# A change to a kernel

A Trainium2 kernel in raw Bass. Each change is traced through the code before it is run; then its result is given, and at the end why.

## The inputs

From the reference program:

~~~python
D_MODEL = 1024
BATCH = 1
SEQ = 512
DEPTH = 1
HGRN_KDIM = 128
HGRN_VDIM = 128
HGRN_HEADS = D_MODEL // HGRN_KDIM
HGRN_WIDTH = HGRN_HEADS * HGRN_KDIM
GLA_CHUNK = 64
SG_CHUNK = 128
SG_GROUP_CH = 128
SG_GROUPS = D_MODEL // SG_GROUP_CH
SG_WIDTH = SG_GROUPS * SG_GROUP_CH
IN_SPLITS = (HGRN_WIDTH, HGRN_WIDTH, HGRN_WIDTH, HGRN_WIDTH, HGRN_WIDTH,
             SG_WIDTH, SG_WIDTH, SG_WIDTH, D_MODEL, D_MODEL)
IN_WIDTH = 5 * HGRN_WIDTH + 3 * SG_WIDTH + 2 * D_MODEL
RMS_EPS = 1e-6
LN_EPS = 1e-5
LB_FLOOR = 1e-20
CHUNK = 64
MIX_WIDTH = D_MODEL
POOL_WIDTH = MIX_WIDTH // 2
POOL_WINDOWS = (2, 4, 8, 16)
POOL_GROUP = POOL_WIDTH // len(POOL_WINDOWS)
ATTN_HEADS = 8
HEAD_DIM = (MIX_WIDTH - POOL_WIDTH) // ATTN_HEADS
ATTN_WIDTH = ATTN_HEADS * HEAD_DIM
IDX_HEADS = 8
IDX_DIM = 64
TOPK_MAX = 256
Q_BLOCK = 128
ROPE_THETA = 10000.0
MEM_TOKENS = 256
MEM_HEADS = 4
MEM_HEAD_DIM = 128
MEM_WIDTH = MEM_HEADS * MEM_HEAD_DIM
N_GROUPS = 4
EXPERTS_PER_GROUP = 8
def setup_inputs(seed=0):
    out = dict(first_inputs(seed))
    for name, value in second_inputs(seed + 1).items():
        if name != "x":
            out[name + "_2"] = value
    return out
def setup_inputs(seed=0):
    import zlib
    import numpy as np
    out = dict(_drawn_inputs(seed))
    spreads = {}
    factors = {'ln_b': 3.783,
     'q_norm_2': 5.612,
     'k_norm_2': 4.76,
     'idx_k_norm_2': 3.475,
     'xattn_norm_2': 5.247,
     'mem_norm_2': 4.311,
     'xattn_q_norm_2': 5.267,
     'xattn_k_norm_2': 7.776,
     'router_group_b_2': 19.16,
     'router_expert_b_2': 35.247,
     'ffn_norm_2': 8.0}
    for name, (base, spread) in spreads.items():
        noise = np.random.default_rng([zlib.crc32(name.encode()), seed]).standard_normal(out[name].shape)
        drawn = base * np.exp(spread * noise) if base else spread * noise
        out[name] = __import__('jax').numpy.asarray(drawn.astype(out[name].dtype))
    for name, factor in factors.items():
        out[name] = (out[name] * factor).astype(out[name].dtype)
    return out
~~~

## The kernel

This version passes the check below. Parts that the changes do not touch are left out, as marked.

~~~python
from contextlib import ExitStack
import numpy as np
import concourse.bass as bass
from concourse import mybir
ALU = mybir.AluOpType
ACT = mybir.ActivationFunctionType
AX_X = mybir.AxisListType.X
F32 = mybir.dt.float32
I32 = mybir.dt.int32
P = 128
T = 512
D = 1024
# ... lines 13 to 25 left out
EXPERTS = 32
EPG = 8
CAP = 64
PAIRS = EXPERTS // 2
SLOT_ROUNDS = T // CAP
# ... lines 31 to 71 left out
    slot, before = UG_SLOT[unit]
# ... lines 73 to 75 left out
class Chain:
# ... lines 77 to 82 left out
    def restart(self):
        self.eng.wait_ge(self.sem, self.n)
        self.eng.sem_clear(self.sem)
        self.n = 0
# ... lines 87 to 226 left out
def gla_stage(core, yaT, vg, uT, gT):
# ... lines 228 to 230 left out
    with ExitStack() as ctx:
# ... lines 232 to 276 left out
        with nc.Block() as block:
# ... lines 278 to 456 left out
            def _(act):
# ... lines 458 to 476 left out
                chain.restart()
                for i in range(HEADS - 1):
# ... lines 479 to 500 left out
                    chain.restart()
# ... lines 502 to 625 left out
            def _(dve):
# ... lines 627 to 645 left out
                chain.restart()
# ... lines 647 to 649 left out
                chain.restart()
# ... lines 651 to 653 left out
                chain.restart()
                for i in range(1, HEADS - 1):
# ... lines 656 to 659 left out
                    chain.restart()
# ... lines 661 to 959 left out
def rope_stage(core, name, tiles, norm, dst, first, J, base=0, z=None, ahead=()):
    nc, dram, hT = core.nc, core.dram, core.hT
    turns = tiles // J
    with ExitStack() as ctx:
# ... lines 964 to 973 left out
        with nc.Block() as block:
            @block.sync
            def _(sp):
                if turns > 1:
                    with sp.Fori(0, turns - 1) as i:
                        for j in range(J):
                            src = w[bass.ds(sp.snap(i * J + (J + j)), 1)].rearrange("d p c -> p (d c)")
# ... lines 981 to 985 left out
            def _(pe):
                with pe.Fori(0, turns) as i:
# ... lines 988 to 1003 left out
            def _(act):
                chain = Chain(act, ach)
                if norm:
                    nc.scalar.preload_act_table_set(LN_EXP)
                    with act.Fori(0, turns) as i:
# ... lines 1009 to 1018 left out
                        chain.restart()
            @block.vector
            def _(dve):
# ... lines 1022 to 1024 left out
                with dve.Fori(0, turns) as i:
# ... lines 1026 to 1034 left out
                    for j in range(J):
                        o = flat(dst[:, bass.ds(dve.snap(i * J + (first + j)), 1)])
# ... lines 1037 to 1043 left out
                    chain.restart()
# ... lines 1045 to 1261 left out
def attention_stage(core, name, qT, kT, v, y, tiles, dh, scale, widths, bias):
# ... lines 1263 to 1267 left out
    with ExitStack() as ctx:
# ... lines 1269 to 1277 left out
        qk, s_done, nm_done, p_done, t_done, t_out, o_done, y_out, dch = (core.sem(name + n) for n in (
            "qk", "s_done", "negmax", "probs", "turned", "turned_out", "o_done", "y_out", "dve_chain"))
        with nc.Block() as block:
            @block.tensor
            def _(pe):
# ... lines 1283 to 1299 left out
                def values(i, u, vcol):
# ... lines 1301 to 1303 left out
                    pe.wait_ge(y_out, i * U + (u + 1))
# ... lines 1305 to 1308 left out
                with pe.Fori(0, tiles // E) as i:
                    vcol = [pe.snap(i * (E * P) + n * dh) for n in range(E * HH)]
# ... lines 1311 to 1319 left out
            def _(act):
# ... lines 1321 to 1333 left out
                with act.Fori(0, tiles // E) as i:
# ... lines 1335 to 1340 left out
            def _(dve):
# ... lines 1342 to 1354 left out
                def store(i, u, ycol):
# ... lines 1356 to 1358 left out
                    nc.vector.tensor_scalar(y[:, b, bass.ds(ycol[e * HH + hh], dh)], pO[:, u % 2, 0:dh], rc[:, u:u + 1], None,
                                            ALU.mult).then_inc(y_out, 1)
                for n, s in enumerate((p_done, t_done, t_out, o_done, y_out)):
                    chain(nc.vector.tensor_copy(core.spare[:, 1:2], core.spare[:, 0:1]))
                    dve.engine_nop().then_inc(s, 2)
                chain.restart()
                with dve.Fori(0, tiles // E) as i:
                    at = [dve.snap(i * E + e) for e in range(E)]
                    ycol = [dve.snap(i * (E * P) + n * dh) for n in range(E * HH)]
# ... lines 1368 to 1380 left out
                    chain.restart()
def sparse_attention_stage(core, qkT, v, bias, yT, first):
# ... lines 1383 to 1386 left out
    with ExitStack() as ctx:
# ... lines 1388 to 1396 left out
        s_done, nm_done, p_done, n_done, t_done, t_out, o_done, y_out, dch = (core.sem("sa_" + n) for n in (
            "scores", "negmax", "probs", "normed", "turned", "turned_out", "o_done", "y_out", "dve_chain"))
        with nc.Block() as block:
            @block.tensor
            def _(pe):
# ... lines 1402 to 1422 left out
                def values(t):
                    pe.wait_ge(t_out, 2 * NB * (t + 1))
                    if t >= 1:
                        pe.wait_ge(y_out, t)
# ... lines 1427 to 1466 left out
            def _(dve):
# ... lines 1468 to 1487 left out
                def store(t):
                    dve.wait_ge(o_done, t + 1)
                    nc.vector.tensor_copy(yT[:, first + t], pO[:]).then_inc(y_out, 1)
# ... lines 1491 to 1554 left out
def moe_front_stage(core, omT, x_rows, gate, most, ix, ixg, hg, hg_in):
# ... lines 1556 to 1558 left out
    UNITS_N = SLOT_ROUNDS * EXPERTS
    h_rows = core.hT[:].rearrange("p k t -> p (k t)").rearrange("p (n d) -> p n d", d=D)
    with ExitStack() as ctx:
# ... lines 1562 to 1566 left out
        before, iota = sb("before", [P, P]), sb("iota", [P, UNITS_N])
# ... lines 1568 to 1590 left out
        with nc.Block() as block:
# ... lines 1592 to 1607 left out
            def _(pe):
# ... lines 1609 to 1645 left out
                for j in range(2 * NB):
                    for x in range(2):
                        units = unit_id[:, j].rearrange("p (u x) -> p u x", x=2)[:, :, x]
                        last = nc.tensor.matmul(pL[CAP * x:CAP * x + CAP, 0:PAIRS], at_slot[:, j], units, start=(j == 0),
# ... lines 1650 to 1652 left out
                for j in range(2 * NB):
                    for x in range(2):
                        units = at_unit[:, j].rearrange("p (u x) -> p u x", x=2)[:, PAIRS:, x]
                        last = nc.tensor.matmul(pR[CAP * x:CAP * x + CAP, PAIRS:P], slot_id[:, j], units, start=(j == 0),
# ... lines 1657 to 1701 left out
            def _(dve):
                chain = Chain(dve, dch)
                def first_max(out, key, x, value, table, where, width):
                    chain(nc.vector.tensor_reduce(value, x, AX_X, ALU.max))
                    chain(nc.vector.tensor_tensor(key, x, value.unsqueeze(2).to_broadcast([P, NB, width]),
# ... lines 1707 to 1762 left out
                def equal(out, n, value):
                    return nc.vector.tensor_tensor(out, iota[:, 0:n].unsqueeze(1).to_broadcast([P, 2 * NB, n]),
                                                   value[:].unsqueeze(2).to_broadcast([P, 2 * NB, n]), ALU.is_equal)
# ... lines 1766 to 1772 left out
                chain(nc.vector.tensor_scalar(ix[:, 0:PAIRS], pL[:, 0:PAIRS], 2.0 * T, None, ALU.add))
                nc.vector.tensor_scalar(ixg[:, 0:PAIRS], ix[:, 0:PAIRS], 1, None, ALU.arith_shift_right).then_inc(ix_ready, 1)
                equal(at_unit, UNITS_N, unit)
                chain(with_id(slot_id[:], at_slot[:], CAP))
                dve.engine_nop().then_inc(spread2, 1)
                dve.wait_ge(expo, 2)
                chain(nc.vector.tensor_reduce(m[:, 3], gx[:], AX_X, ALU.add))
                nc.vector.tensor_tensor(m[:, 5], m[:, 2], m[:, 1], ALU.subtract).then_inc(expo, 1)
                chain(nc.vector.tensor_reduce(m[:, 6, 0:1], pC, AX_X, ALU.max))
                chain(nc.vector.tensor_copy(most[:], m[:, 6, 0:1]))
                dve.wait_ge(expo, 4)
                chain(nc.vector.scalar_tensor_tensor(out=m[:, 4], in0=m[:, 5], scalar=1.0, in1=m[:, 3], op0=ALU.add,
                                                     op1=ALU.mult))
                chain(nc.vector.reciprocal(gate[:, :, 0], m[:, 4]))
                chain(nc.vector.tensor_tensor(gate[:, :, 1], gate[:, :, 0], m[:, 5], ALU.mult))
                dve.wait_ge(listed2, 1)
                chain(nc.vector.tensor_scalar(ix[:, PAIRS:P], pR[:, PAIRS:P], 2.0 * T, None, ALU.add))
                nc.vector.tensor_scalar(ixg[:, PAIRS:P], ix[:, PAIRS:P], 1, None, ALU.arith_shift_right)
    for j in range(KT):
        core.w_n[j] += 16
def experts_stage(core, most, ix, ixg, hg, hg_in):
    nc, dram = core.nc, core.dram
    with ExitStack() as ctx:
        def sb(n, shape, dt=F32):
            return ctx.enter_context(nc.sbuf_tensor("ex_" + n, shape, dt))
        ixc = sb("ix", [P, 7], I32)
        hgT = sb("rowsT", [P, KT, P])
        sa, hid, hidT = sb("silu", [P, 2, FF]), sb("hidden", [P, 2, FF]), sb("hiddenT", [P, 2, FF])
        ys = sb("y", [P, 2, D])
        preset = sb("preset", [P, 16])
        pG = ctx.enter_context(nc.psum_tensor("ex_p_gu", [P, 2, 512], F32))
        pT = ctx.enter_context(nc.psum_tensor("ex_p_T", [P, 2, 512], F32))
        pH = ctx.enter_context(nc.psum_tensor("ex_p_H", [P, 512], F32))
        pY = ctx.enter_context(nc.psum_tensor("ex_p_Y", [P, 2, 512], F32))
        y_out, y_free = [core.sem("y_stored"), core.sem("y_stored")], core.sem("y_free")
        ix_ready, t_done, ta_out, tb_out, gu_done, silu_done, hid_done, th_done, hT_done, d_done, ya, yb = (
            core.sem(n) for n in ("ix_ready", "rows_turned", "turned_a", "turned_b", "gate_up", "silu", "hidden",
                                  "hidden_turned", "hiddenT", "down", "y_a", "y_b"))
        gw, dw = core.gu_in, core.dn_in
        gu = [[core.pair_gu(e, h) for h in range(2)] for e in range(2)]
        dn = [core.pair_dn(e) for e in range(2)]
        dch, ach = core.sem("dve_chain"), core.sem("act_chain")
        with nc.Block() as block:
            @block.sync
            def _(sp):
                def run(r):
                    first, n = r * PAIRS, PAIRS
                    if not isinstance(r, int):
                        sp.wait_ge(gu_done, first)
                        sp.wait_ge(d_done, first)
                        core.first_pairs(sp, None)
                    with sp.Fori(0, n // 2 - 1) as i:
                        for e in range(2):
                            gu_src, dn_src = core.pair_weights(i * 2 + (2 + e))
                            done = sp.snap(i * 2 + (first + e + 1))
                            sp.wait_ge(gu_done, done)
                            core.load_pair_gu(sp, e, gu_src)
                            sp.wait_ge(d_done, done)
                            core.load_pair_dn(sp, e, dn_src)
                run(0)
                with sp.If(sp.value_load(most[0:1, 0:1], min_val=0, max_val=T) > CAP):
                    with sp.Fori(1, SLOT_ROUNDS) as r:
                        run(r)
            @block.gpsimd
            def _(pool):
                def column(src, u):
                    return src[:, u:u + 1] if isinstance(u, int) else src[:, bass.ds(u, 1)]
                def gather(u, e):
                    pool.wait_ge(t_done, u + 1)
                    chain(nc.gpsimd.tensor_copy(ixc[:, e:e + 1], column(ixg, u)))
                    nc.gpsimd.indirect_dma_start(
                        out=hg[:, e, :], out_offset=None, in_=core.h_rows[:],
                        in_offset=bass.IndirectOffsetOnAxis(ap=ixc[:, e:e + 1], axis=0),
                        bounds_check=T - 1, oob_is_err=False).then_inc(hg_in[e], 16)
                def scatter(u, e):
                    own = ixc[:, 2 + e:3 + e]
                    chain(nc.gpsimd.tensor_copy(own, column(ix, u)))
                    pool.wait_ge(ya, u + 2)
                    nc.gpsimd.tensor_tensor(ixc[:, 4:5], own, own, ALU.add)
                    pool.wait_ge(yb, u + 2)
                    nc.gpsimd.tensor_tensor(ixc[:, 5:6], own, own, ALU.add)
# ... lines 1854 to 1880 stand in the diff
            def _(pe):
                def turn(u, e, seq):
                    pe.wait_ge(hg_in[e], seq)
                    pe.wait_ge(ta_out, u + 1)
                    pe.wait_ge(tb_out, u + 1)
                    for k in range(KT):
                        last = nc.tensor.transpose(pT[:, k // 4, (k % 4) * P:(k % 4 + 1) * P],
                                                   hg[:, e, k * P:(k + 1) * P], core.ident[:])
                    last.then_inc(t_done, 1)
                def gate_up(u, e, w):
                    pe.wait_ge(ta_out, u + 2)
                    pe.wait_ge(tb_out, u + 2)
                    pe.wait_ge(hid_done, u + 1)
                    for k in range(KT):
                        if k % 4 == 0:
                            pe.wait_ge(gw[e][k // 4], w)
                        for x in range(2):
                            rows = slice(CAP * x, CAP * x + CAP)
                            last = nc.tensor.matmul(pG[rows, e, :], hgT[:, k, rows], gu[e][k // 4][:, x, k % 4, :],
                                                    start=(k == 0), stop=(k == KT - 1))
                    last.then_inc(gu_done, 1)
                def turn_hidden(u, e):
                    pe.wait_ge(hid_done, u + 3)
                    pe.wait_ge(hT_done, u + 1)
                    for f in range(FF // P):
                        last = nc.tensor.transpose(pH[:, f * P:(f + 1) * P], hid[:, e, f * P:(f + 1) * P],
                                                   core.ident[:])
                    last.then_inc(th_done, 1)
                def down(u, e, w):
                    pe.wait_ge(dw[e], w)
                    pe.wait_ge(hT_done, u + 2)
                    pe.wait_ge(ya, u + 1)
                    pe.wait_ge(yb, u + 1)
                    for half in range(2):
                        for f in range(FF // P):
                            for x in range(2):
                                rows = slice(CAP * x, CAP * x + CAP)
                                last = nc.tensor.matmul(pY[rows, half, :], hidT[:, e, f * P + CAP * x:f * P + CAP * x + CAP],
                                                        dn[e][:, x, f, half * 512:half * 512 + 512], start=(f == 0),
                                                        stop=(f == FF // P - 1))
                    last.then_inc(d_done, 1)
                def run(r):
                    first, n = r * PAIRS, PAIRS
                    h = r * (PAIRS // 2)
                    gate_up(first, 0, 16 * (h + 1))
                    turn(first + 1, 1, 16 * (h + 1))
                    turn_hidden(first, 0)
                    with pe.Fori(0, n // 2 - 1) as i:
                        u = pe.snap(i * 2 + (first + 1))
                        w = pe.snap(i * 16 + 16 * (h + 1))
                        gate_up(u, 1, w)
                        turn(u + 1, 0, w + 16)
                        down(u - 1, 0, w)
                        turn_hidden(u, 1)
                        gate_up(u + 1, 0, w + 16)
                        turn(u + 2, 1, w + 16)
                        down(u, 1, w)
                        turn_hidden(u + 1, 0)
                    u, w = first + n - 1, 16 * (h + n // 2)
                    gate_up(u, 1, w)
                    turn(u + 1, 0, w + 16)
                    down(u - 1, 0, w)
                    turn_hidden(u, 1)
                    down(u, 1, w)
                turn(0, 0, 16)
                run(0)
                with pe.If(pe.value_load(most[0:1, 0:1], min_val=0, max_val=T) > CAP):
                    with pe.Fori(1, SLOT_ROUNDS) as r:
                        run(r)
            @block.scalar
            def _(act):
                def silu(u, e):
                    act.wait_ge(gu_done, u + 1)
                    act.wait_ge(hid_done, u + 1)
                    nc.scalar.activation(sa[:, e], pG[:, e, 0:FF], ACT.Silu).then_inc(silu_done, 1)
                def copy_y(u, e):
                    act.wait_ge(d_done, u + 1)
                    act.wait_ge(y_free, u + 1)
                    nc.scalar.copy(ys[:, e, 0:512], pY[:, 0, :]).then_inc(ya, 1)
                def run(r):
                    first, n = r * PAIRS, PAIRS
                    silu(first, 0)
                    with act.Fori(0, n // 2 - 1) as i:
                        u = act.snap(i * 2 + (first + 1))
# ... lines 1965 to 1973 left out
                with act.If(act.value_load(most[0:1, 0:1], min_val=0, max_val=T) > CAP):
                    with act.Fori(1, SLOT_ROUNDS) as r:
                        run(r)
            @block.vector
            def _(dve):
                chain = Chain(dve, dch)
                def copy_rows(u):
                    dve.wait_ge(t_done, u + 3)
                    if not (isinstance(u, int) and u == 0):
# ... lines 1983 to 1987 left out
                def hidden(u, e):
                    dve.wait_ge(silu_done, u + 1)
                    if not (isinstance(u, int) and u == 0):
# ... lines 1991 to 1995 left out
                def copy_y(u, e):
                    dve.wait_ge(d_done, u + 1)
                    dve.wait_ge(y_free, u + 1)
                    nc.vector.tensor_copy(ys[:, e, 512:1024], pY[:, 1, :]).then_inc(yb, 1)
                def run(r):
                    first, n = r * PAIRS, PAIRS
# ... lines 2002 to 2004 left out
                    with dve.Fori(0, n // 2 - 1) as i:
                        u = dve.snap(i * 2 + (first + 1))
# ... lines 2007 to 2020 left out
                for j, (s, n) in enumerate(((ta_out, 1), (tb_out, 1), (t_done, 2), (hid_done, 2), (hT_done, 1), (ya, 1),
                                            (yb, 1), (y_free, 2))):
# ... lines 2023 to 2025 left out
                with dve.If(dve.value_load(most[0:1, 0:1], min_val=0, max_val=T) > CAP):
                    with dve.Fori(1, SLOT_ROUNDS) as r:
# ... lines 2028 to 2150 left out
def layout(inputs):
# ... lines 2152 to 2180 left out
    arr["w_gu"] = np.ascontiguousarray(gu.reshape(PAIRS, 2, 2, KT // 2, P, 2 * FF).transpose(0, 4, 2, 1, 3, 5)).reshape(
        PAIRS, P, 2, -1)
    arr["w_dn"] = np.ascontiguousarray(dw.reshape(PAIRS, 2, FF // P, P, D).transpose(0, 3, 1, 2, 4)).reshape(PAIRS, P, -1)
# ... lines 2184 to 2195 left out
def shape_constants():
# ... lines 2197 to 2226 left out
    extra["moe_iota"] = np.ascontiguousarray(np.broadcast_to(np.arange(SLOT_ROUNDS * EXPERTS, dtype=np.float32),
                                                             (P, SLOT_ROUNDS * EXPERTS)))
# ... lines 2229 to 2241 left out
~~~

## The check

Each version is built for the chip and then run in the instruction-level simulator with its race detector on. The run must end, and the outputs must be finite and agree with the reference within bounds. A version can fail by a data race, a semaphore race, a deadlock, NaN or inf, wrong values, a read of memory that it has not written, or a refusal by the build. The simulator fills memory that was never written with NaN and refuses most reads of bytes that still belong to an earlier tile.

## Change 1, to the kernel above

~~~diff
--- before.py
+++ after.py
@@ -1854,27 +1854,44 @@
                     nc.gpsimd.indirect_dma_start(
                         out=core.Y[:], out_offset=bass.IndirectOffsetOnAxis(ap=ixc[:, 2 + e:3 + e], axis=0),
                         in_=ys[:, e, :], in_offset=None, bounds_check=2 * T - 1, oob_is_err=False).then_inc(y_out[e], 16)
+                def y_is_out(e, value):
+                    pool.wait_ge(y_out[e], value)
+                    nc.gpsimd.tensor_tensor(ixc[:, 6:7], ixc[:, 2 + e:3 + e], ixc[:, 2 + e:3 + e], ALU.add).then_inc(y_free, 1)
                 def run(r):
                     first, n = r * PAIRS, PAIRS
-                    with pool.Fori(0, n // 2) as i:
-                        for e in range(2):
-                            u = pool.snap(i * 2 + (first + e))
-                            gather(u + 3, 1 - e)
-                            scatter(u, e)
-                            pool.wait_ge(y_out[e], i * 16 + 16 * (r * (n // 2) + 1))
-                            nc.gpsimd.tensor_tensor(ixc[:, 6:7], ixc[:, 2 + e:3 + e], ixc[:, 2 + e:3 + e],
-                                                    ALU.add).then_inc(y_free, 1)
+                    h = r * (n // 2)
+                    gather(first + 3, 1)
+                    scatter(first, 0)
+                    if not isinstance(r, int):
+                        y_is_out(1, h * 16)
+                    chain.restart()
+                    with pool.Fori(0, n // 2 - 1) as i:
+                        u = pool.snap(i * 2 + (first + 1))
+                        out = pool.snap(i * 16 + 16 * (h + 1))
+                        gather(u + 3, 0)
+                        scatter(u, 1)
+                        y_is_out(0, out)
+                        gather(u + 4, 1)
+                        scatter(u + 1, 0)
+                        y_is_out(1, out)
                         chain.restart()
+                    u = first + n - 1
+                    gather(u + 3, 0)
+                    scatter(u, 1)
+                    y_is_out(0, (h + n // 2) * 16)
+                    chain.restart()
                 chain = Chain(pool, ix_ready)
                 gather(1, 1)
                 gather(2, 0)
                 chain.restart()
                 run(0)
+                pool.wait_ge(y_out[1], 16 * (PAIRS // 2))
                 for e in range(2):
                     pool.wait_ge(hg_in[e], 16 * (PAIRS // 2 + 2 - e))
                 with pool.If(pool.value_load(most[0:1, 0:1], min_val=0, max_val=T) > CAP):
                     with pool.Fori(1, SLOT_ROUNDS) as r:
                         run(r)
+                    pool.wait_ge(y_out[1], 16 * (SLOT_ROUNDS * PAIRS // 2))
                     for e in range(2):
                         pool.wait_ge(hg_in[e], 16 * (SLOT_ROUNDS * PAIRS // 2 + 2 - e))
             @block.tensor
~~~

### Trace

1. The single hunk, in diff order:
- New helper `y_is_out(e, value)`: waits `y_out[e]`, then a Pool add into `ixc[:, 6:7]`, increment on `y_free`.
- `run`: the loop over pairs becomes a prologue (gather, scatter, optional `y_is_out(1, h * 16)`, restart), a loop of `n // 2 - 1` trips, and an epilogue.
- After `run(0)`: a new wait on `y_out[1]` at 128.
- After the overflow rounds: a new wait on `y_out[1]` at 16 * 64 = 1024.
Touched: `ixc`, `hg`, `ys`, `core.Y`, and the semaphores `y_out`, `y_free`, `ix_ready` (the chain).

2. Which units are gathered? Before, u = 0..15 gave `gather(3)` to `gather(18)`. After: the prologue gives 3. Trips i = 0..6 have u = 1, 3, ..., 13 and give 4,5 / 6,7 / ... / 16,17. The epilogue, u = 15, gives 18. Even units use slot 0 and odd units slot 1, as before. Round r = 1 starts at 19. The last round ends at 112 + 18 = 130, the same last column as before. With the early gathers, slot 0 receives units 0, 2, ..., 130, which is 66, and slot 1 receives 1, ..., 129, which is 65. These match `16 * (SLOT_ROUNDS * PAIRS // 2 + 2 - e)`.

3. Which units are scattered? 0 in the prologue, then 1,2 / 3,4 / ... / 13,14, then 15. All sixteen appear once, with slot equal to parity.

4. Do the `y_out` thresholds match? In trip 0 with h = 0, `out` = 16: `y_is_out(0, 16)` covers unit 0 and `y_is_out(1, 16)` covers unit 1. In trip 3, `out` = 64: slot 0 has units 0, 2, 4, 6 and slot 1 has 1, 3, 5, 7. In trip 6, `out` = 112: units 12 and 13. The epilogue waits slot 0 at 128, unit 14. Unit 15 is met by `pool.wait_ge(y_out[1], 16 * (PAIRS // 2))` = 128. Round 1 has h = 8, so `y_is_out(1, h * 16)` also asks for 128, and its trip 0 asks for 144, units 16 and 17. All counts are right.

5. Can a different scatter's partial increments satisfy a wait? The Trainium skill's DMA page warns of two DMAs in flight on one semaphore. On slot 0, unit 2 is scattered only after `y_is_out(0, 16)`. On slot 1, unit 3 is scattered after `y_is_out(1, 16)`, and unit 17 after the prologue's `y_is_out(1, 128)`. Two scatters can now be in flight, but on different semaphores. No threshold can be met by the wrong increments.

6. Is an index column overwritten under a live scatter? `scatter(u, e)` rewrites `ixc[:, 2 + e:3 + e]`, last read by the scatter of u - 2. Unit 2 writes column 2 after Pool waited for unit 0; unit 3 writes column 3 after unit 1. Unit 16 writes column 2 after the epilogue's wait for unit 14. The dummy add in `y_is_out` also reads that column, but a gather's `chain(...)` copy lies between it and the next rewrite: in trip 0, `y_is_out(0)`, `gather(5, 1)`, `scatter(2, 0)`. The `chain(...)` wait on that copy, a later Pool instruction than the add, comes before the rewrite. Column 6 has one writer engine, and the `chain(...)` waits of a gather and a scatter lie between its successive writes. Nothing remains here.

7. Is `ixc[:, e:e + 1]` free when a gather rewrites it? `gather(u, e)` waits `t_done >= u + 1`. With the preset of 2 this means the turn of u - 2 is complete, and `turn` waited on `hg_in[e]` for that gather. The same wait frees `hg[:, e, :]`.

8. Is `ys` released at the right time? `copy_y(u, e)` waits `y_free >= u + 1`. With preset 2, that needs u - 1 releases, units 0 to u - 2 in order. The new order of releases is 0, 1, 2, ..., 14, then 15 at the next round's start. Unit 2 needs 3 and gets it from unit 0. Unit 16 needs 17 = 2 + 15, units 0..14. Unit 17 needs 18, from the round prologue. No release comes before its scatter's completion, so an early overwrite is excluded.

9. Does the later release close a cycle? Pool holds `free(u-1)` behind `gather(u+3)` and `scatter(u)`. `scatter(u)` needs both copies of unit u, and those need `free(u-2)`, already given. `gather(u+3)` needs `turn(u+1)`, which PE places before `down(u-1)`. The copy waiting on `free(u-1)` is that of u + 1, and it needs `down(u+1)`, later than that turn in PE order. Concretely: unit 0's release follows `gather(4)` (turn 2) and `scatter(1)` (`y_free` 2, preset); the first copy that needs it is `copy_y(2)`. The copy order on ACT and DVE is left out, but a copy of u + 1 placed before the row copies that `turn(u+1)` needs would already wait on a later `down`.

10. The round boundary: with r = 1, `gather(19, 1)` needs turn 17, issued in PE's round prologue, and `scatter(16)` needs `copy_y(16)`, whose `y_free` 17 is present after unit 14. Then unit 15 is released and `copy_y(17)` may go. If no overflow round runs, unit 15's release never arrives, but the last copy, unit 15, waits only for 16. No wait is left hanging.

11. Chain counts: each `gather` and `scatter` uses the chain once. The restart before the inner loop sets `n` to 0, the body ends with a restart, and the epilogue also restarts before the outer loop repeats. Every trip sees the same chain values. The call body of `Chain` is left out.

12. Do the two scatters now in flight race in DRAM? Before, each scatter was waited for before the next. Now `scatter(1, 1)` is issued while unit 0 may still be writing, and both name `out=core.Y[:]`. Queue order does not help: the Trainium skill's DMA page says two DMAs through one engine are not ordered. The rows decide. `ix` is a matmul of one-hot selections plus `2.0 * T`; an empty slot gives 2T = 1024, dropped by `bounds_check=2 * T - 1`. A filled slot carries the id of one token-choice pair, each with a single unit and slot, so rows are distinct. The code building those one-hots is partly left out. On real bytes there is no overlap. Whether a detector charges the whole tensor to an indirect write is not shown; this stays as a risk.

13. Is everything in `Y` before the stage ends? `y_out[0]` is waited at (h + 8) * 16 in the epilogue and `y_out[1]` by the new final waits, in both the one-round and eight-round paths.

14. Operands: the helper's add is the old one, on SBUF, legal for Pool. `first + 3` and `first + n - 1` enter `bass.ds` as expressions; `u + 3` already did so unsnapped. In `run(0)` the prologue's and epilogue's column indices are integers and take the plain slice. No tensor grows.

15. Weighing: counts, buffer releases, index columns and chain all close. The riskiest new access is the second scatter into `core.Y` beside the first, closed by distinct pair rows and `bounds_check=2 * T - 1` dropping empty slots. The only plausible failure is a data race reported on `Y`. A pass is the forecast.

Verdict before the run: it passes the check (chance of passing: 71 in 100).

### Result

The version passed the check. It also gave the right result on a Trainium2 chip.

## Why change 1 passed

A near version deadlocked:

~~~text
DeadlockException: Deadlock detected!
simulate(): machine quiescent with 5 timeline(s) still parked — deadlock:
  Core 0: PL waits for an instruction of its own.
  The program has branches, so an instruction said to be still to come may never run.
  Core 0: PL is stuck at I-7855 (RegisterMove, just before kernel.py:1843): ix_ready_191 (Sem157) is 1 and must be >= 3. PL I-7846 (TensorCopy, kernel.py:1842) adds 1 on each pass of its loop, and PL is stuck in that loop at I-7855; 13 more instructions would add to it.
[cut]
~~~

From that version to this one:

~~~diff
--- before.py
+++ after.py
@@ -1865,4 +1865,5 @@
                     if not isinstance(r, int):
                         y_is_out(1, h * 16)
+                    chain.restart()
                     with pool.Fori(0, n // 2 - 1) as i:
                         u = pool.snap(i * 2 + (first + 1))
~~~

The change could most easily have broken at the entry to the inner loop on Pool. The new prologue `gather(first + 3, 1)` and `scatter(first, 0)` makes two chain steps before `pool.Fori(0, n // 2 - 1)`. The chain's targets are fixed when the program is built, while `restart` does `self.eng.sem_clear(self.sem)` and `self.n = 0`. A loop body ending in `chain.restart()` therefore repeats correctly only if it is also entered with a count of zero. This rule comes from the code of `restart`.

The added `chain.restart()` before the loop supplies that: each trip then makes four chain steps from 0 and clears again. The epilogue's restart gives the outer loop the same start.

The near version lacked only that line. Its body was built with a count of 2, so its first gather's copy needed 3. Trip 0 would have 2 + 1 = 3 and pass, and the closing restart clears to 0. On trip 1 the copy gives 1, as the message says: `ix_ready_191` "is 1 and must be >= 3", with the blamed TensorCopy adding 1 "on each pass of its loop". That the parked pass is trip 1 is likely; the message does not number it.

The completions of the overlapping scatters are counted apart on the two `y_out[e]`, and `y_free` holds back the rewriting of `ys`; neither orders their writes into `core.Y`, which rest on distinct rows.

The trace in hindsight. The forecast was right. Step 11 decided it: it named the restart before the inner loop, the zero count at entry and the restart before the outer loop repeats. The near version lacked the first of these restarts, and so the zero count at entry; it had the epilogue's restart. The final weighing ranked overlapping scatters into `core.Y` as the riskiest point instead, though the near run shows the chain entry was at least as fragile.

Step 12 rested on left-out one-hot code for the distinct rows. The pass settles that the detector reported no race on `Y` in that run, and the chip gave the right result. Step 9 left the copy order on ACT and DVE open; the pass shows no deadlock on the path run. Whether the overflow rounds ran is not shown.

To carry over. When a loop is peeled around a counter whose targets are fixed at build time and whose body ends in a clear, check that the peeled prologue also clears it before entry, and trace the second trip as well as the first.
